# A change to a kernel

A Trainium2 kernel in raw Bass. Each change is traced through the code before it is run; then its result is given, and at the end why.

## The inputs

From the reference program:

~~~python
D_MODEL = 1024
BATCH = 1
SEQ = 512
DEPTH = 2
GRID_W = 64
CTX_LEN = 256
N_EVEN = (DEPTH + 1) // 2
N_ODD = DEPTH // 2
MLA_HEADS = 8
MLA_Q_RANK = 384
MLA_KV_RANK = 256
MLA_NOPE = 64
MLA_ROPE = 32
MLA_V = 64
MLA_QK = MLA_NOPE + MLA_ROPE
GQA_HEADS = 8
GQA_KV_HEADS = 2
GQA_DIM = 64
EVEN_SPLITS = (MLA_Q_RANK, MLA_KV_RANK, MLA_ROPE, GQA_HEADS * GQA_DIM,
               GQA_KV_HEADS * GQA_DIM, GQA_KV_HEADS * GQA_DIM)
EVEN_IN = sum(EVEN_SPLITS)
EVEN_MIX = MLA_HEADS * MLA_V + GQA_HEADS * GQA_DIM
MLSTM_HEADS = 8
MLSTM_QK = 64
MLSTM_V = 128
MLSTM_CONV = 3
MLSTM_CHUNK = 64
ODD_SPLITS = (2 * MLSTM_HEADS * MLSTM_QK, MLSTM_HEADS * MLSTM_V, MLSTM_HEADS * MLSTM_V, 4 * MLSTM_HEADS)
ODD_IN = sum(ODD_SPLITS)
D_FF = 2816
FFN_CONV = 3
Q_BLOCK = 128
ROPE_THETA = 10000.0
EPS = 1e-6
DEPTH_2 = 1
CHUNK = 64
HEAD_DIM = 64
A_HEADS = 4
A_LEFT_CHUNKS = 8
A_BAND = (A_LEFT_CHUNKS + 1) * CHUNK
REL_CLIP = 128
B_HEADS = 4
IDX_HEADS = 4
IDX_DIM = 64
TOPK_MAX = 256
def setup_inputs(seed=0):
    out = dict(first_inputs(seed))
    for name, value in second_inputs(seed + 1).items():
        if name != "x":
            out[name + "_2"] = value
    return out
def setup_inputs(seed=0):
    import zlib
    import numpy as np
    out = dict(_drawn_inputs(seed))
    spreads = {}
    factors = {'norm1_g': 3.468,
     'ffn_conv_b': 6.473,
     'mla_qa_g': 8.0,
     'mla_kva_g': 8.0,
     'mla_q_g': 8.0,
     'mla_k_g': 8.0,
     'gqa_q_g': 8.0,
     'gqa_k_g': 8.0,
     'ml_conv_b': 6.783,
     'ml_out_g': 4.331,
     'g_mix_2': 3.97,
     'qk_gain_a_2': 8.0,
     'rel_bias_2': 8.0,
     'qk_gain_b_2': 8.0,
     'g_idx_k_2': 7.298,
     'conv_b_2': 3.386,
     'lru_ba_2': 36.422,
     'lru_bx_2': 25.45,
     'b_gate_2': 22.596,
     'g_ffn_2': 4.125}
    for name, (base, spread) in spreads.items():
        noise = np.random.default_rng([zlib.crc32(name.encode()), seed]).standard_normal(out[name].shape)
        drawn = base * np.exp(spread * noise) if base else spread * noise
        out[name] = __import__('jax').numpy.asarray(drawn.astype(out[name].dtype))
    for name, factor in factors.items():
        out[name] = (out[name] * factor).astype(out[name].dtype)
    return out
~~~

## The kernel

This version passes the check below. Parts that the changes do not touch are left out, as marked.

~~~python
from contextlib import ExitStack, contextmanager
import numpy as np
import concourse.bass as bass
from concourse import mybir
F32 = mybir.dt.float32
F32R = mybir.dt.float32r
ALU = mybir.AluOpType
ACT = mybir.ActivationFunctionType
AX = mybir.AxisListType
P = 128
D, KD = 1024, 8
LAT, CTX = 512, 256
ALL = LAT + CTX
D_FF, KF = 2816, 22
HIDDEN_PARTS = {0: (8, 8, 6), 1: (11, 11), 2: (11, 11)}
# ... lines 16 to 35 left out
        self.sem, self.base = sem, 0
class Chain:
    def __init__(self, engine, count):
        self.engine, self.count, self.n, self.turn = engine, count, 0, None
    def step(self, instruction):
        instruction.then_inc(self.count.sem, 1)
        self.n += 1
    def sync(self):
        if self.turn is None:
            self.engine.wait_ge(self.count.sem, self.count.base + self.n)
        else:
            i, per = self.turn
            self.engine.wait_ge(self.count.sem, i * per + (self.count.base + self.n))
# ... lines 49 to 57 left out
    def close(self):
        self.count.base += self.n
# ... lines 60 to 80 left out
class Kernel:
    def __init__(self, nc, arrays, stack):
        self.nc, self.d, self.temps = nc, arrays, 0
        sem = lambda name: Count(stack.enter_context(nc.semaphore(name)))
        self.sb = lambda name, shape: stack.enter_context(nc.sbuf_tensor(name, shape, F32))
# ... lines 86 to 95 left out
        for chunk, (name, _, _) in enumerate(self.chunks):
# ... lines 97 to 105 left out
        self.pe_a = sem("pe_a")
        self.pe_b = sem("pe_b")
        self.pe_c = sem("pe_c")
        self.pe_d = sem("pe_d")
        self.act_a = sem("act_a")
        self.act_b = sem("act_b")
        self.act_c = sem("act_c")
        self.dve_a = sem("dve_a")
        self.dve_b = sem("dve_b")
        self.dve_c = sem("dve_c")
        self.dve_d = sem("dve_d")
        self.dve_e = sem("dve_e")
        self.pool_a = sem("pool_a")
        self.norm_scaled = sem("norm_scaled")
        self.norm_high = sem("norm_high")
        self.norm_shifted = sem("norm_shifted")
        self.norm_low = [sem("norm_low_even"), sem("norm_low_odd")]
        self.stored = sem("stored")
        self.dve_chain = sem("dve_chain")
# ... lines 125 to 131 stand in the diff
        self.ones = self.sb("ones", [P, P])
        self.ones64 = self.sb("ones64", [P, P])
        self.c_parts = stack.enter_context(nc.sbuf_tensor("c_parts", [P, KD, 4], F32R))
        self.mod = self.sb("mod", [P, 48, 2])
        self.rinv = self.sb("rinv", [P, ALL])
# ... lines 137 to 139 left out
    def temp(self, name, shape, dtype=F32):
        if self.space is not None and dtype == F32 and \
                self.space_at + int(np.prod(shape[1:])) <= self.space.shape[1]:
            return self.carve(shape)
        self.temps += 1
        return self.nc.sbuf_tensor(f"{name}_{self.temps}", shape, dtype)
    @contextmanager
    def arena(self, tensor):
        names = "p a b c"[:2 * len(tensor.shape) - 1]
        self.space = tensor[:].rearrange(f"{names} -> p ({names[2:]})")
        self.space_at = 0
        yield
        self.space = None
# ... lines 153 to 162 left out
    def activations(self, tokens):
        with self.temp("h_high", [P, KD, tokens], F32R) as self.h_high, \
                self.temp("h_low", [P, KD, tokens], F32R) as self.h_low:
            yield
    @contextmanager
    def split_weights(self):
        with self.temp("w_high", [P, 2, SLOT], F32R) as self.w_high, \
                self.temp("w_low", [P, 2, SLOT], F32R) as self.w_low:
            yield
    def begin_split(self, names, ahead=True):
        first, (start, count, _) = self.first(names[0]), self.plan[names[-1]]
# ... lines 174 to 182 left out
    def split_high(self, act, chunk, i=0):
# ... lines 184 to 189 left out
        self.nc.scalar.activation(self.w_high[:, n % 2, 0:floats], self.ring[:, chunk % RING, 0:floats],
                                  ACT.Copy).then_inc(self.high_ready.sem, 1)
# ... lines 192 to 201 left out
    def parts(self, chunk, kt, cols):
# ... lines 203 to 211 left out
    def feature_products(self, chunk, block):
        w_high, w_low = self.parts(chunk, KD, 256)
        at = slice(block * P, block * P + P)
        return [(w[:, k, at], lambda a, e, h=h, k=k: h[:, k, a:e])
                for k in range(KD) for w, h in ((w_high, self.h_high), (w_high, self.h_low), (w_low, self.h_high))]
    def token_products(self, chunk, t, cols):
        w_high, w_low = self.parts(chunk, KD, cols)
        at = slice(t * P, t * P + P)
        return [(h[:, k, at], w[:, k, :])
                for k in range(KD) for h, w in ((self.h_high, w_high), (self.h_high, w_low), (self.h_low, w_high))]
    def product(self, pe, out, chunk, kt, cols, block, high, low, tokens, i=0, on_tile=None):
# ... lines 223 to 226 left out
        at = slice(block * P, block * P + P)
# ... lines 228 to 239 left out
    def v(self, name, k=0, n=1, rows=P):
        at, _ = VEC[name]
        return self.vec[0:rows, at + k:at + k + n]
# ... lines 243 to 254 left out
    def stream(self, sp, names):
        lo = self.first(names[0]) + RING
        n0, count, _ = self.plan[names[-1]]
        hi = min(n0 + count + RING, len(self.chunks))
        at = lo
# ... lines 260 to 292 left out
        def _(sp):
            sp.dma_start(K.vec[:], K.d["vec"]).then_inc(K.loaded.sem, 16)
            for c in range(RING):
                K.send(sp, c)
            for t, name in ((K.ident[:], "ident"), (K.ones64[:], "ones64"), (K.xT[:], "xT")):
                sp.dma_start(t, K.d[name]).then_inc(K.tokens_loaded.sem, 16)
        @block.vector
        def _(dve):
            nc.vector.memset(K.ones[:], 1.0)
            nc.vector.memset(K.eps[:], EPS)
            dve.wait_ge(K.loaded.sem, 16)
            for c, (name, dim) in enumerate(Q_GAINS):
                nc.vector.tensor_scalar(K.qgain[:, c:c + 1], K.v(name), float(dim) ** -0.5, None, ALU.mult)
            dve.wait_ge(K.act_a.sem, 2)
            nc.vector.tensor_tensor(K.c_parts[:, :, 2:4], silu_c[:], K.c_parts[:, :, 0:2].bitcast(F32), ALU.subtract)
        @block.scalar
        def _(act):
            act.wait_ge(K.loaded.sem, 16)
            nc.scalar.activation(silu_c[:].rearrange("p k c -> p (k c)"), K.v("silu_in", 0, 16),
                                 ACT.Silu).then_inc(K.act_a.sem, 1)
            act.wait_ge(K.act_a.sem, 1)
            nc.scalar.activation(K.c_parts[:, :, 0:2], silu_c[:], ACT.Copy).then_inc(K.act_a.sem, 1)
# ... lines 315 to 319 left out
    first = K.first(name)
    filled, free, turned = K.pe_a, K.free, K.pe_b
    K.begin_split([name], ahead=False)
    with K.temp("mod_rows", [4, 6 * D]) as rows, nc.Block() as block:
        @block.sync
        def _(sp):
            K.stream(sp, [name])
# ... lines 327 to 376 left out
def norm_stage(K, src, dst, nt, tokens, gain, scale=None, shift=None):
    nc = K.nc
    parts = spans(tokens)
# ... lines 380 to 384 left out
        block = stack.enter_context(nc.Block())
# ... lines 386 to 401 left out
        def _(pe):
            for k in range(nt):
                pe.wait_ge(sq_ready.sem, sq_ready.base + k + 1)
                for a, b in parts:
                    mm = nc.tensor.matmul(stat[:, a:b], K.ones[:], sq[:, k % 2, a:b], start=k == 0, stop=k == nt - 1)
                mm.then_inc(stat_used.sem, 1)
# ... lines 408 to 436 left out
        def _(act):
            for k in range(KD):
                if k >= 2:
                    act.wait_ge(stat_used.sem, stat_used.base + k - 1)
                nc.scalar.activation(sq[:, k % 2, :], K.xT[:, k, 0:tokens], ACT.Square).then_inc(sq_ready.sem, 1)
            act.wait_ge(stat_used.sem, stat_used.base + KD)
            nc.scalar.activation(K.rinv[:, 0:tokens], stat[:, 0:tokens], ACT.Sqrt, bias=K.eps[:],
                                 scale=1.0 / D)
        @block.tensor
        def _(pe):
            for k in range(KD):
                pe.wait_ge(sq_ready.sem, sq_ready.base + k + 1)
                for a, b in spans(tokens):
                    mm = nc.tensor.matmul(stat[:, a:b], K.ones[:], sq[:, k % 2, a:b], start=k == 0, stop=k == KD - 1)
                mm.then_inc(stat_used.sem, 1)
# ... lines 452 to 455 left out
        self.K, self.parts, self.gain, self.scale, self.shift, self.y = K, spans(tokens), gain, scale, shift, y
        self.scaled, self.high_done, self.low_done = K.norm_scaled, K.norm_high, K.norm_low
    def wait_tile(self, pe, k):
        low = self.low_done[k % 2]
        pe.wait_ge(low.sem, low.base + k // 2 + 1)
    def act(self, act):
        K = self.K
# ... lines 463 to 478 left out
        K = self.K
# ... lines 480 to 492 left out
        K, nc = self.K, self.K.nc
# ... lines 494 to 522 left out
        for low in self.low_done:
            low.base += KD // 2
def project_stage(K, names, tokens, blocks, store, beside=None, norm=None):
    nc = K.nc
    first = K.first(names[0])
# ... lines 528 to 532 left out
        def _(sp):
            K.stream(sp, names)
        @block.tensor
        def _(pe):
            for b in range(blocks):
                if b >= 4:
                    pe.wait_ge(free[b % 4].sem, free[b % 4].base + b // 4)
                K.product(pe, K.pairs[b % 4], first + b // 2, KD, 256, b % 2, K.h_high, K.h_low,
                          tokens, on_tile=(lambda k: norm.wait_tile(pe, k)) if norm and b == 0 else None
                          ).then_inc(filled.sem, 1)
# ... lines 543 to 571 left out
        def _(pool):
            if norm:
                norm.pool(pool)
            if beside is not None:
                K.split_fresh_low(pool, on=nc.gpsimd)
                for b in range(0, blocks, 2):
                    K.split_low(pool, first + b // 2 + 1, on=nc.gpsimd)
# ... lines 579 to 583 left out
def ffn_up_stage(K, layer, part, tokens, high, low, norm=None):
    nc = K.nc
    name = f"w_up{layer}_{part}"
    first, kt, at = K.first(name), HIDDEN_PARTS[layer][part], sum(HIDDEN_PARTS[layer][:part])
    parts = spans(tokens)
# ... lines 589 to 593 left out
    one = lambda ap: ap.rearrange("p o t -> p (o t)")
    with ExitStack() as stack:
        gate = stack.enter_context(K.temp("gate", [P, 2, ALL]))
        block = stack.enter_context(nc.Block())
        @block.sync
        def _(sp):
            K.stream(sp, [name])
# ... lines 601 to 684 left out
        def _(pool):
            if norm:
                norm.pool(pool)
# ... lines 688 to 701 left out
def residual_split_stage(K, name, high, low, kt, per, tokens, gate, raw=None, ahead=True, stats=True,
                         reload=False):
    nc = K.nc
    first = K.first(name)
    parts = spans(tokens)
    pairs = 3 if stats else 4
# ... lines 708 to 713 left out
        def _(sp):
            if reload:
                sp.dma_start(K.xT[:], K.d["xT"]).then_inc(K.loaded.sem, 16)
            K.stream(sp, [name])
# ... lines 718 to 798 left out
def ffn(K, layer, tokens, gate, gain, scale=None, shift=None):
# ... lines 800 to 811 left out
def heads_stage(K, names, tiles, tokens, tables, rot, norm=None):
    nc = K.nc
    parts = spans(tokens)
# ... lines 815 to 817 left out
    gained, normed, sin_ready = K.dve_a, K.dve_b, K.dve_c
# ... lines 819 to 826 left out
    with ExitStack() as stack:
        sb = lambda name, shape: stack.enter_context(K.temp(name, shape))
# ... lines 829 to 833 left out
        block = stack.enter_context(nc.Block())
        @block.sync
        def _(sp):
            sp.dma_start(trig[:], K.d[tables]).then_inc(K.loaded.sem, 16)
            sp.dma_start(rotm[:], K.d[rot]).then_inc(K.loaded.sem, 16)
            K.stream(sp, names)
# ... lines 840 to 878 left out
        def _(act):
# ... lines 880 to 882 left out
            for j in range(n + 1):
# ... lines 884 to 886 left out
                if j < n:
# ... lines 888 to 891 left out
                    raw = K.pairs[j % 2][0:r, 0:tokens]
# ... lines 893 to 910 left out
        def _(dve):
# ... lines 912 to 915 left out
            for j in range(n + 2):
                if j < n and first_of[tiles[j]["chunk"]] == j:
                    K.split_low(dve, tiles[j]["chunk"] + 1)
                if 1 <= j <= n:
# ... lines 920 to 927 left out
                    to = y1[0:r, b, 0:tokens] if t["rope"] else t["dst"]
# ... lines 929 to 942 left out
        def _(pool):
# ... lines 944 to 947 left out
            for j in range(n):
# ... lines 949 to 951 left out
                pool.wait_ge(normed.sem, normed.base + j + 1)
# ... lines 953 to 969 left out
def token_major_stage(K, names, jobs, ones=None, on_pool=None, ahead=True):
# ... lines 971 to 974 left out
    with nc.Block() as block:
        @block.sync
        def _(sp):
            K.stream(sp, names)
        @block.tensor
        def _(pe):
            for j, (chunk, last, mms, cols, dst) in enumerate(jobs):
# ... lines 982 to 985 left out
                for m, (lhs, rhs) in enumerate(mms):
# ... lines 987 to 989 left out
                    pe.wait_ge(filled.sem, filled.base + j + 1)
                    pe.sem_inc(K.w_used.sem, 1)
        if on_pool is not None:
            block.gpsimd(on_pool)
# ... lines 994 to 999 stand in the diff
            K.split_fresh_high(act)
            for j in range(len(jobs)):
                if starts[j]:
                    act.wait_ge(filled.sem, filled.base + j)
                    K.split_high(act, jobs[j][0] + 1)
# ... lines 1005 to 1007 left out
                nc.scalar.activation(jobs[j][4], source(j), ACT.Copy).then_inc(free[j % 4].sem, 1)
        @block.vector
        def _(dve):
# ... lines 1011 to 1013 left out
            for j in range(len(jobs)):
# ... lines 1015 to 1019 left out
                nc.vector.tensor_copy(jobs[j][4], source(j)).then_inc(free[j % 4].sem, 1)
# ... lines 1021 to 1023 left out
def attention_stage(K, turns, steps_of, stage_q=None, stage_steps=0, stage_on_dve=False):
    nc = K.nc
    scored, transposed, summed = K.pe_a, K.pe_b, K.pe_c
    maxed, copied, out_ready, biased = K.dve_a, K.dve_b, K.dve_c, K.dve_d
    exped, staged = K.act_a, K.pool_a
# ... lines 1029 to 1033 left out
    with ExitStack() as stack:
        sb = lambda name, shape: stack.enter_context(K.temp(name, shape))
        width = max(s["nk"] for s in probe)
        prob, probT = sb("prob", [P, 2, width]), sb("probT", [P, 2, width])
        scores = sb("scores", [P, 2, width]) if with_bias else None
        stats = sb("stats", [P, 3, 4])
        block = stack.enter_context(nc.Block())
# ... lines 1041 to 1046 left out
        if stage_q is not None and not stage_on_dve:
            @block.gpsimd
            def _(pool):
                pool.sem_inc(scored.sem, 1)
                chain = Chain(pool, K.pool_chain)
                with chain.loop(turns, stage_steps) as i:
                    pool.wait_ge(scored.sem, i * n + (scored.base + 1))
                    stage_q(nc.gpsimd, chain, i).then_inc(staged.sem, 1)
                chain.close()
        lead = 0 if stage_q is None else 1
        @block.tensor
        def _(pe):
            def body(i):
                steps = steps_of(i)
                if stage_q is not None:
                    pe.wait_ge(staged.sem, i + (staged.base + 1))
                for m in range(n + 2):
# ... lines 1064 to 1078 left out
                    if 1 <= m <= n:
                        j = m - 1
                        pe.wait_ge(exped.sem, i * n + (exped.base + j + 1))
# ... lines 1082 to 1086 left out
        def _(act):
            def body(i):
                for m, s in enumerate(steps_of(i)):
                    act.wait_ge(maxed.sem, i * n + (maxed.base + m + 1))
                    lo = s["keys"][0][0]
                    src = scores[:, m % 2, 0:s["nk"]] if with_bias else K.pairs[m % 2][:, lo:lo + s["nk"]]
                    nc.scalar.activation(prob[:, m % 2, 0:s["nk"]], src, ACT.Exp, bias=stats[:, 0, m % 4:m % 4 + 1],
                                         accum_out=stats[:, 1, m % 4:m % 4 + 1]).then_inc(exped.sem, 1)
            loop(act, body)
        @block.vector
        def _(dve):
            chain = Chain(dve, K.dve_chain)
            if stage_on_dve:
                dve.sem_inc(scored.sem, 1)
            def body(i):
                if stage_on_dve:
                    dve.wait_ge(scored.sem, i * n + (scored.base + 1))
                    stage_q(nc.vector, chain, i).then_inc(staged.sem, 1)
                steps = steps_of(i)
                for m in range(n + 2):
                    if m < n:
                        s = steps[m]
                        dve.wait_ge(scored.sem, i * n + (scored.base + lead + m + 1))
                        lo = s["keys"][0][0]
                        src = K.pairs[m % 2][:, lo:lo + s["nk"]]
                        if with_bias:
                            to = scores[:, m % 2, 0:s["nk"]]
                            chain.step(nc.vector.tensor_tensor(to, src, s["bias"], ALU.add))
                            chain.sync()
                            src = to
                        nc.vector.tensor_reduce(stats[:, 0, m % 4:m % 4 + 1], src, AX.X, ALU.max,
                                                negate=True).then_inc(maxed.sem, 1)
                    if 1 <= m <= n:
                        j = m - 1
                        dve.wait_ge(transposed.sem, i * n + (transposed.base + j + 1))
                        nk = steps[j]["nk"]
                        nc.vector.tensor_copy(probT[:, j % 2, 0:nk], pt[:, 0:nk]).then_inc(copied.sem, 1)
# ... lines 1124 to 1132 left out
            else:
                with chain.loop(turns, n * (2 if with_bias else 1) + (stage_steps if stage_on_dve else 0)) as i:
                    body(i)
            chain.close()
    for c in (transposed, summed, maxed, copied, out_ready, exped):
        c.base += n * turns
# ... lines 1139 to 1144 stand in the diff
    width = tiles_t * P
    with nc.Block() as block:
        @block.tensor
        def _(pe):
            for k in range(tiles_k):
                if k >= 4:
                    pe.wait_ge(free[k % 4].sem, free[k % 4].base + k // 4)
                for t in range(tiles_t):
                    mm = nc.tensor.transpose(K.pairs[k % 4][:, t * P:t * P + P], src[:, t, k * P:k * P + P], K.ident[:])
                mm.then_inc(filled.sem, 1)
        @block.scalar
        def _(act):
            for k in range(0, tiles_k, 2):
                act.wait_ge(filled.sem, filled.base + k + 1)
                nc.scalar.activation(dst[:, k, 0:width], K.pairs[k % 4][:, 0:width], ACT.Copy).then_inc(free[k % 4].sem, 1)
        @block.vector
        def _(dve):
            for k in range(1, tiles_k, 2):
                dve.wait_ge(filled.sem, filled.base + k + 1)
                nc.vector.tensor_copy(dst[:, k, 0:width], K.pairs[k % 4][:, 0:width]).then_inc(free[k % 4].sem, 1)
    filled.base += tiles_k
    for s in range(4):
        free[s].base += len(range(s, tiles_k, 4))
def mix0(K):
# ... lines 1169 to 1180 stand in the diff
                return "dve", lambda chain, ps: nc.vector.tensor_copy(low[:, b, :], ps[:, 0:ALL])
            with K.temp("normed", [P, 3, ALL]) as y:
                project_stage(K, ["w_att_lo"], ALL, 6, store, norm=Norm(K, ALL, K.v("norm1_0", 0, 8), 1, 0, y))
            first = K.first("w_att_gqa")
            tiles = []
            for b in range(6):
                tiles.append(dict(
# ... lines 1188 to 1198 stand in the diff
        norm_stage(K, low[:, 3:5, :], low[:, 3:5, :], 2, ALL, K.v("kva_g", 0, 2))
        gq, gkv = K.first("w_qb"), K.first("w_kvb")
        tiles = []
        for h in range(8):
            tiles.append(dict(
                chunk=gq + h // 4, rows=96, sums=K.ones[0:96, 0:96], scale=1 / 96, rope=True, gain=K.qgain[0:96, 0:1],
                mms=[(K.slot(gq + h // 4, 3, 384)[:, k, h % 4 * 96:h % 4 * 96 + 96], lambda a, e, k=k: low[:, k, a:e]) for k in range(3)],
                dst=qT[0:96, h, :]))
        for h in range(8):
            tiles.append(dict(
                chunk=gkv, rows=96, sums=K.ones[0:96, 0:96], scale=1 / 96, rope=True, gain=K.v("mk_g", rows=96),
                mms=[(K.slot(gkv, 2, 768)[:, k, h * 96:h * 96 + 96], lambda a, e, k=k: low[:, 3 + k, a:e])
                     for k in range(2)] + [(K.ident[:, 0:96], lambda a, e: low[:, 5, a:e])],
                dst=kT[:, h, :]))
        heads_stage(K, ["w_qb", "w_kvb"], tiles, ALL, "trig_mla", "rot_mla")
# ... lines 1214 to 1276 stand in the diff
def gate_stage(K, keysT, floorT, top, norm):
    nc = K.nc
    g = K.first("w_ml_gate")
    w_parts = K.parts(g, KD, P)
    K.begin_split(["w_ml_gate"])
    R = 64
    with ExitStack() as stack:
        sb = lambda name, shape: stack.enter_context(K.temp(name, shape))
        gi, gx, soft, run = (sb(n, [R, ALL]) for n in ("gi", "gx", "soft", "run"))
        zero, high = sb("zero", [R, ALL]), sb("high", [R, ALL])
        block = stack.enter_context(nc.Block())
        @block.sync
        def _(sp):
            K.stream(sp, ["w_ml_gate"])
        @block.tensor
        def _(pe):
# ... lines 1293 to 1301 left out
            mm.then_inc(K.pe_a.sem, 1)
            pe.wait_ge(K.dve_b.sem, K.dve_b.base + 1)
            for t in range(6):
                mm = nc.tensor.transpose(K.pairs[2][:, t * R:t * R + R], gi[:, t * P:t * P + P], K.ident[0:R, 0:R])
            mm.then_inc(K.pe_b.sem, 1)
            pe.wait_ge(K.act_b.sem, K.act_b.base + 1)
            for t in range(4):
                mm = nc.tensor.transpose(K.pairs[3][:, t * R:t * R + R], soft[:, t * P:t * P + P], K.ident[0:R, 0:R])
            mm.then_inc(K.pe_b.sem, 1)
        @block.scalar
        def _(act):
# ... lines 1313 to 1316 left out
            act.wait_ge(K.dve_a.sem, K.dve_a.base + 1)
# ... lines 1318 to 1321 left out
            nc.scalar.activation(soft[:], soft[:], ACT.Ln, bias=K.ones[0:R, 0:1]).then_inc(K.act_a.sem, 1)
            act.wait_ge(K.dve_c.sem, K.dve_c.base + 1)
            nc.scalar.activation(soft[:, 0:LAT], gx[:, 0:LAT], ACT.Exp, scale=-1.0).then_inc(K.act_b.sem, 1)
            chain.close()
        @block.vector
        def _(dve):
# ... lines 1328 to 1332 left out
            dve.wait_ge(K.pe_a.sem, K.pe_a.base + 1)
# ... lines 1334 to 1362 left out
        def _(pool):
            norm.pool(pool)
# ... lines 1365 to 1367 left out
def conv_qk_stage(K, qT, kT):
    nc = K.nc
    first = K.first("w_ml_qk")
# ... lines 1371 to 1374 left out
    with ExitStack() as stack:
        buf = stack.enter_context(K.temp("buf", [P, 2, ALL]))
        block = stack.enter_context(nc.Block())
        @block.sync
        def _(sp):
            K.stream(sp, ["w_ml_qk"])
        @block.tensor
        def _(pe):
            for b in range(8):
                if b >= 4:
                    pe.wait_ge(conved.sem, conved.base + b - 3)
                K.product(pe, K.pairs[b % 4], first + b // 2, KD, 256, b % 2, K.h_high, K.h_low,
                          parts_of(b)[-1][1]).then_inc(done.sem, 1)
# ... lines 1388 to 1405 left out
        def _(dve):
            chain = Chain(dve, K.dve_chain)
            K.split_fresh_low(dve)
            for b in range(8):
# ... lines 1410 to 1412 left out
                ps = K.pairs[b % 4]
# ... lines 1414 to 1426 left out
def mlstm_stage(K, qT, kT, keysT, floorT, top, val, sig, yT):
    nc = K.nc
    spread, scored, summed, turned = K.pe_a, K.pe_b, K.pe_c, K.pe_d
    weighed, rooted = K.act_a, K.act_b
    mixed, read, normed, diag_ready, out_ready = K.dve_a, K.dve_b, K.dve_c, K.dve_d, K.dve_e
    staged = K.pool_a
    order = [4, 5, 0, 1, 2, 3]
    one = lambda ap: ap.rearrange("p o t -> p (o t)")
    beyond = lambda s, d: (0, LAT) if s >= 4 else (((s + 1) * P, LAT) if d == 0 else (0, s * P))
    with ExitStack() as stack:
        sb = lambda name, shape: stack.enter_context(K.temp(name, shape))
# ... lines 1438 to 1440 left out
        prob = sb("prob", [P, 2, 6, LAT])
# ... lines 1442 to 1445 left out
        block = stack.enter_context(nc.Block())
        @block.sync
        def _(sp):
            sp.dma_start(causal[:], K.d["causal"]).then_inc(K.loaded.sem, 16)
# ... lines 1450 to 1597 left out
        sb = lambda name, shape: outer.enter_context(K.temp(name, shape))
        keysT, floorT, top = sb("keysT", [P, 6, 64]), sb("floorT", [P, 4, 64]), sb("top", [64, LAT])
        qT, kT, sig = sb("qT", [P, 4, LAT]), sb("kT", [P, 4, ALL]), sb("sig", [P, 8, LAT])
        val = sb("val", [P, 6, 8, 129])
# ... lines 1602 to 1627 left out
    jobs = [(t, h) for t in range(1, 4) for h in range(4)]
    with K.temp("rl", [P, 2, LAT]) as rl, nc.Block() as block:
        @block.sync
        def _(sp):
            sp.dma_start(rel[:], K.d["rel"]).then_inc(K.loaded.sem, 16)
        @block.tensor
        def _(pe):
            for j, (t, h) in enumerate(jobs):
                if j >= 4:
                    pe.wait_ge(relus.sem, relus.base + j - 3)
                nc.tensor.matmul(K.pairs[j % 4][:, 0:P * (t + 1)], iqT[:, h, t * P:t * P + P],
                                 ikT[:, 0:P * (t + 1)], start=True, stop=True).then_inc(dots.sem, 1)
        @block.scalar
        def _(act):
            for j, (t, h) in enumerate(jobs):
                act.wait_ge(dots.sem, dots.base + j + 1)
                if j >= 2:
                    act.wait_ge(added.sem, added.base + j - 1)
                nc.scalar.activation(rl[:, j % 2, 0:P * (t + 1)], K.pairs[j % 4][:, 0:P * (t + 1)],
                                     ACT.Relu).then_inc(relus.sem, 1)
# ... lines 1648 to 1678 left out
        nk = P * (t + 1)
        score = pen[:, t, 0:nk]
        for _ in range(TOPK // 8):
# ... lines 1682 to 1691 left out
        sb = lambda name, shape: stack.enter_context(K.temp(name, shape))
# ... lines 1693 to 1695 left out
        block = stack.enter_context(nc.Block())
        @block.sync
        def _(sp):
            K.stream(sp, ["w2_lru"])
# ... lines 1700 to 1786 left out
    first = K.first("w2_merge")
# ... lines 1788 to 1790 left out
    bank = lambda c: K.pairs[c // 2][:, 512 * (c % 2):512 * (c % 2) + LAT]
    with ExitStack() as stack:
        sb = lambda name, shape: stack.enter_context(K.temp(name, shape))
        sg, part = sb("sg", [P, 3, LAT]), sb("part", [P, LAT])
        block = stack.enter_context(nc.Block())
        @block.sync
        def _(sp):
            K.stream(sp, ["w2_merge"])
# ... lines 1799 to 1876 left out
        sb = lambda name, shape: outer.enter_context(K.temp(name, shape))
# ... lines 1878 to 1881 left out
        first = K.first("w2_heads")
# ... lines 1883 to 1941 left out
def store_stage(K, tokens=LAT):
    with K.nc.Block() as block:
        @block.sync
        def _(sp):
            sp.dma_start(K.d["out"], K.xT[:, :, 0:tokens]).then_inc(K.stored.sem, 16)
            sp.wait_ge(K.stored.sem, 16)
def build(nc, arrays):
    with ExitStack() as stack:
        K = Kernel(nc, arrays, stack)
# ... lines 1951 to 1964 left out
        both = np.stack([left.reshape(k, n // P, P), right.reshape(k, n // P, P)], 2)
        return pack(both.reshape(k, 2 * n), 256)
    def put_ffn(layer, up, down):
        at = 0
# ... lines 1969 to 2016 left out
    both = np.concatenate([pair(gt[:, :D], gt[:, D:2 * D]), pair(gt[:, 2 * D:], a["w_branch_2"][0])], 1)
# ... lines 2018 to 2022 left out
        at, n = VEC[name]
# ... lines 2024 to 2071 left out
        col = np.tile(np.arange(64), rows).astype(np.float32)
        nf = dim // 4
        inv = (np.float32(10000.0) ** (-np.arange(nf, dtype=np.float32) / nf)).astype(np.float32)
# ... lines 2075 to 2095 left out
    inv = (1.0 / (np.float32(10000.0) ** (np.arange(0, 64, 2, dtype=np.float32) / 64))).astype(np.float32)
# ... lines 2097 to 2113 left out
~~~

## The check

Each version is built for the chip and then run in the instruction-level simulator with its race detector on. The run must end, and the outputs must be finite and agree with the reference within bounds. A version can fail by a data race, a semaphore race, a deadlock, NaN or inf, wrong values, a read of memory that it has not written, or a refusal by the build. The simulator fills memory that was never written with NaN and refuses most reads of bytes that still belong to an earlier tile. The race detector takes semaphore waits and drains, with what follows from them, as order. Queue order serves between TensorE's matmuls and transposes, except in the row-tile case below; on another engine it does not order a compute instruction's write after an earlier compute instruction's read, whatever the distance. It also counts as data races, when nothing orders them, two engines on one PSUM bank and 32-partition quadrant, reads included; two matmuls from different row tiles of one tiling mode into one bank and quadrant; and two Pool instructions in which different Q7 cores both read or both write the same 16 partitions, the cores being counted from each operand's start partition. A wait on an engine's compute instruction covers its earlier compute instructions. Most reads of SBUF or PSUM bytes last written under another tensor's name are refused, padding included.

## Change 1, to the kernel above

~~~diff
--- before.py
+++ after.py
@@ -125,7 +125,8 @@
         self.act_chain = sem("act_chain")
         self.pool_chain = sem("pool_chain")
         self.free = [sem(f"psum_free{s}") for s in range(4)]
-        self.pairs = [stack.enter_context(nc.psum_tensor(f"pair{i}", [P, 1024], F32)) for i in range(4)]
+        self.psum = stack.enter_context(nc.psum_tensor("pair", [P, 4096], F32))
+        self.pairs = [self.psum[:, 1024 * i:1024 * i + 1024] for i in range(4)]
         self.xT = self.sb("xT", [P, KD, ALL])
         self.vec = self.sb("vec", [P, NVEC])
         self.ident = self.sb("ident", [P, P])
@@ -994,6 +995,8 @@
         def source(j):
             ps = K.pairs[j % 4][:, 0:jobs[j][3]]
             shape = jobs[j][4].shape
+            if len(shape) == 4:
+                return ps.rearrange("p (g a c) -> p g a c", g=shape[1], a=shape[2])
             return ps.rearrange("p (h c) -> p h c", h=shape[1]) if len(shape) == 3 else ps
         @block.scalar
         def _(act):
@@ -1139,6 +1142,224 @@
     scored.base += n * turns + lead
     if stage_q is not None:
         staged.base += turns
+UNITS = 16
+STEPS = 7
+PEAKS = 7
+def attend_stage(K, qT, kT, gqT, gkT, val, mixT, ident_r):
+    nc = K.nc
+    scored, probed, rowed, weighted = K.pe_a, K.pe_b, K.pe_c, K.pe_d
+    highs, exped, row_ready = K.act_a, K.act_b, K.act_c
+    maxed, normed, ones_ready, topped, ctx_normed = K.dve_a, K.dve_b, K.dve_c, K.dve_d, K.dve_e
+    lows = K.pool_a
+    peaks_after = {2: (0,), 3: (1, 2), 4: (3, 4), 5: (5, 6)}
+    gqa = lambda u: u < 8
+    data = lambda u: (slice(64 * (u % 2), 64 * (u % 2) + 64) if gqa(u) else slice(0, 96))
+    aug = lambda u: 0 if gqa(u) and u % 2 else 96
+    deep = lambda u: P if gqa(u) and u % 2 else 97
+    new_keys = lambda u: not gqa(u) or u % 4 < 2
+    query = lambda u: gqT[data(u), u // 2, :] if gqa(u) else qT[:, u - 8, :]
+    keys = lambda u: gkT[data(u), u // 4, :] if gqa(u) else kT[:, u - 8, :]
+    staged = lambda u: sum(1 + new_keys(w) for w in range(u + 1))
+    def values(u, c):
+        pair = 4 + u // 4 if gqa(u) else (u - 8) // 2
+        return val[:, pair, c, 64 * (u % 2):64 * (u % 2) + P]
+    rows_of = lambda u: slice(64 * (u % 2), 64 * (u % 2) + 64)
+    sums_of = lambda u: slice(64 - 64 * (u % 2), P - 64 * (u % 2))
+    tile_of = lambda u: 4 + u // 2 if gqa(u) else (u - 8) // 2
+    peak = lambda u, n: K.psum[:, 512 * ((PEAKS * u + n) % 3):512 * ((PEAKS * u + n) % 3) + 512]
+    scores = lambda g: K.psum[:, 1536 + 512 * (g % 2):2048 + 512 * (g % 2)]
+    out_lat = lambda u: K.psum[:, 2560 + 512 * (u % 2):3072 + 512 * (u % 2)]
+    out_ctx = lambda u: K.psum[:, 3584 + 256 * (u % 2):3840 + 256 * (u % 2)]
+    with ExitStack() as stack:
+        split = lambda name: stack.enter_context(nc.sbuf_tensor(name, [P, 2, ALL], F32R))
+        q_high, q_low, k_high, k_low = (split(n) for n in ("q_high", "q_low", "k_high", "k_low"))
+        top = stack.enter_context(nc.sbuf_tensor("top_score", [P, 2, 6], F32R))
+        parts = stack.enter_context(K.temp("part_score", [P, 2, 8]))
+        prob = stack.enter_context(K.temp("prob", [P, 3, LAT]))
+        inv = stack.enter_context(K.temp("inv", [P, ALL]))
+        block = stack.enter_context(nc.Block())
+        @block.tensor
+        def _(pe):
+            def peak_piece(u, n):
+                b, r = u % 2, data(u)
+                if n == 0:
+                    pe.wait_ge(highs.sem, highs.base + staged(u))
+                if PEAKS * u + n >= 3:
+                    pe.wait_ge(maxed.sem, maxed.base + PEAKS * u + n - 2)
+                if n < 3:
+                    first = (4, 0, 2)[n]
+                    jobs = [(first, 0, LAT, ALL), (first + 1, CTX, LAT, ALL)]
+                else:
+                    jobs = [(n - 3, 0, 0, LAT)]
+                for t, at, a, e in jobs:
+                    mm = nc.tensor.matmul(peak(u, n)[:, at:at + e - a], q_high[r, b, t * P:t * P + P],
+                                          k_high[r, b, a:e], start=True, stop=True)
+                mm.then_inc(scored.sem, 1)
+            def top_row(u):
+                pe.wait_ge(topped.sem, topped.base + u + 1)
+                for t in range(6):
+                    mm = nc.tensor.matmul(K.psum[0:1, t * P:t * P + P], top[:, u % 2, t:t + 1], ident_r[:],
+                                          start=True, stop=True)
+                mm.then_inc(rowed.sem, 1)
+            def score_step(u, s):
+                g, b, r = STEPS * u + s, u % 2, slice(0, deep(u))
+                if s == 0:
+                    pe.wait_ge(row_ready.sem, row_ready.base + u + 1)
+                    pe.wait_ge(lows.sem, lows.base + u + 1)
+                if g >= 2:
+                    pe.wait_ge(exped.sem, exped.base + g - 1)
+                jobs = [(s, 0, LAT, 0)] if s < 6 else [(4, LAT, ALL, 0), (5, LAT, ALL, CTX)]
+                for c, a, e, at in jobs:
+                    to, ks = scores(g)[:, at:at + e - a], slice(c * P, c * P + P)
+                    nc.tensor.matmul(to, k_high[r, b, ks], q_high[r, b, a:e], start=True, stop=False)
+                    nc.tensor.matmul(to, k_high[r, b, ks], q_low[r, b, a:e], start=False, stop=False)
+                    mm = nc.tensor.matmul(to, k_low[r, b, ks], q_high[r, b, a:e], start=False, stop=True)
+                mm.then_inc(probed.sem, 1)
+            def value_step(u, s):
+                g = STEPS * u + s
+                if s == 0 and u >= 2:
+                    pe.wait_ge(normed.sem, normed.base + u - 1)
+                if s == 6 and u >= 2 and u % 2 == 0:
+                    pe.wait_ge(ctx_normed.sem, ctx_normed.base + u // 2)
+                pe.wait_ge(exped.sem, exped.base + g + 1)
+                if s < 6:
+                    mm = nc.tensor.matmul(out_lat(u), values(u, s), prob[:, g % 3, :], start=s == 0, stop=s == 5)
+                else:
+                    for n, c in enumerate((4, 5)):
+                        mm = nc.tensor.matmul(out_ctx(u), values(u, c), prob[:, g % 3, n * CTX:n * CTX + CTX],
+                                              start=n == 0, stop=n == 1)
+                mm.then_inc(weighted.sem, 1)
+            pe.wait_ge(ones_ready.sem, ones_ready.base + 1)
+            for n in range(PEAKS):
+                peak_piece(0, n)
+            top_row(0)
+            for u in range(UNITS):
+                for s in range(STEPS):
+                    score_step(u, s)
+                    if s >= 2:
+                        value_step(u, s - 2)
+                    if u + 1 < UNITS:
+                        for n in peaks_after.get(s, ()):
+                            peak_piece(u + 1, n)
+                if u + 1 < UNITS:
+                    top_row(u + 1)
+                value_step(u, 5)
+                value_step(u, 6)
+        @block.scalar
+        def _(act):
+            def stage_high(u):
+                if new_keys(u):
+                    nc.scalar.activation(k_high[data(u), u % 2, :], keys(u), ACT.Copy).then_inc(highs.sem, 1)
+                nc.scalar.activation(q_high[data(u), u % 2, :], query(u), ACT.Copy).then_inc(highs.sem, 1)
+            def place_row(u):
+                act.wait_ge(rowed.sem, rowed.base + u + 1)
+                nc.scalar.activation(q_high[aug(u):aug(u) + 1, u % 2, :], K.psum[0:1, 0:ALL],
+                                     ACT.Copy).then_inc(row_ready.sem, 1)
+            act.wait_ge(ones_ready.sem, ones_ready.base + 1)
+            stage_high(0)
+            place_row(0)
+            for u in range(UNITS):
+                for s in range(STEPS):
+                    g = STEPS * u + s
+                    act.wait_ge(probed.sem, probed.base + g + 1)
+                    if g >= 3:
+                        act.wait_ge(weighted.sem, weighted.base + g - 2)
+                    nc.scalar.activation(prob[:, g % 3, :], scores(g), ACT.Exp).then_inc(exped.sem, 1)
+                    if s == 0 and u + 1 < UNITS:
+                        if u > 0:
+                            act.wait_ge(probed.sem, probed.base + STEPS * u)
+                        if u + 1 == 9:
+                            act.wait_ge(ones_ready.sem, ones_ready.base + 2)
+                        stage_high(u + 1)
+                if u + 1 < UNITS:
+                    place_row(u + 1)
+        @block.vector
+        def _(dve):
+            chain = Chain(dve, K.dve_chain)
+            nc.vector.memset(k_high[64:96, 0, :].bitcast(F32), 0.0)
+            nc.vector.memset(k_low[64:97, 0, :].bitcast(F32), 0.0)
+            nc.vector.memset(q_high[64:96, 0, :].bitcast(F32), 0.0)
+            nc.vector.memset(q_low[64:97, 0, :].bitcast(F32), 0.0)
+            nc.vector.memset(k_high[96:97, 0, :].bitcast(F32), 1.0)
+            chain.step(nc.vector.memset(k_high[0:64, 1, :].bitcast(F32), 0.0))
+            chain.sync()
+            nc.vector.memset(k_high[0:1, 1, :].bitcast(F32), 1.0)
+            nc.vector.memset(k_low[0:64, 1, :].bitcast(F32), 0.0)
+            nc.vector.memset(q_high[0:64, 1, :].bitcast(F32), 0.0)
+            nc.vector.memset(q_low[0:64, 1, :].bitcast(F32), 0.0).then_inc(ones_ready.sem, 1)
+            def reduce_max(u, n):
+                dve.wait_ge(scored.sem, scored.base + PEAKS * u + n + 1)
+                if n == 0:
+                    to, src = top[:, u % 2, 4:6], peak(u, n).rearrange("p (a c) -> p a c", a=2)
+                elif n < 3:
+                    to, src = parts[:, u % 2, 2 * n - 2:2 * n], peak(u, n).rearrange("p (a c) -> p a c", a=2)
+                else:
+                    to, src = parts[:, u % 2, n + 1:n + 2], peak(u, n)
+                nc.vector.tensor_reduce(to, src, AX.X, ALU.max, negate=True).then_inc(maxed.sem, 1)
+            def join_max(u):
+                dve.wait_ge(maxed.sem, maxed.base + PEAKS * u + PEAKS)
+                nc.vector.tensor_tensor(top[:, u % 2, 0:4], parts[:, u % 2, 0:4], parts[:, u % 2, 4:8],
+                                        ALU.min).then_inc(topped.sem, 1)
+            def invert_lat(u, a, e):
+                chain.step(nc.vector.reciprocal(inv[rows_of(u), a:e], out_lat(u)[sums_of(u), a:e]))
+            def scale_lat(u):
+                chain.sync()
+                nc.vector.tensor_tensor(mixT[rows_of(u), tile_of(u), 0:LAT], out_lat(u)[rows_of(u), :],
+                                        inv[rows_of(u), 0:LAT], ALU.mult).then_inc(normed.sem, 1)
+            def invert_ctx(u):
+                chain.step(nc.vector.reciprocal(inv[rows_of(u), LAT:ALL], out_ctx(u)[sums_of(u), :]))
+            def scale_ctx(u):
+                return nc.vector.tensor_tensor(mixT[rows_of(u), tile_of(u), LAT:ALL], out_ctx(u)[rows_of(u), :],
+                                               inv[rows_of(u), LAT:ALL], ALU.mult)
+            for n in range(PEAKS):
+                reduce_max(0, n)
+            join_max(0)
+            for u in range(UNITS + 1):
+                ahead, pair_done = u + 1 < UNITS, u > 0 and u % 2 == 0
+                if u > 0:
+                    dve.wait_ge(weighted.sem, weighted.base + STEPS * u)
+                    invert_lat(u - 1, 0, CTX)
+                    invert_lat(u - 1, CTX, LAT)
+                if u == 8:
+                    dve.wait_ge(probed.sem, probed.base + STEPS * u)
+                    nc.vector.memset(k_high[96:97, 1, :].bitcast(F32), 1.0)
+                    nc.vector.memset(k_low[96:97, 1, :].bitcast(F32), 0.0)
+                    nc.vector.memset(q_low[96:97, 1, :].bitcast(F32), 0.0).then_inc(ones_ready.sem, 1)
+                if ahead:
+                    reduce_max(u + 1, 0)
+                if u > 0:
+                    scale_lat(u - 1)
+                if ahead:
+                    reduce_max(u + 1, 1)
+                    reduce_max(u + 1, 2)
+                if pair_done:
+                    invert_ctx(u - 2)
+                if ahead:
+                    reduce_max(u + 1, 3)
+                if pair_done:
+                    invert_ctx(u - 1)
+                if ahead:
+                    for n in range(4, PEAKS):
+                        reduce_max(u + 1, n)
+                    join_max(u + 1)
+                if pair_done:
+                    chain.sync()
+                    scale_ctx(u - 2)
+                    scale_ctx(u - 1).then_inc(ctx_normed.sem, 1)
+            chain.close()
+        @block.gpsimd
+        def _(pool):
+            for u in range(UNITS):
+                pool.wait_ge(highs.sem, highs.base + staged(u))
+                b, r = u % 2, data(u)
+                if new_keys(u):
+                    nc.gpsimd.tensor_tensor(k_low[r, b, :], keys(u), k_high[r, b, :].bitcast(F32), ALU.subtract)
+                nc.gpsimd.tensor_tensor(q_low[r, b, :], query(u), q_high[r, b, :].bitcast(F32),
+                                        ALU.subtract).then_inc(lows.sem, 1)
+    for c, n in ((scored, PEAKS * UNITS), (probed, STEPS * UNITS), (rowed, UNITS), (weighted, STEPS * UNITS),
+                 (highs, staged(UNITS - 1)), (exped, STEPS * UNITS), (row_ready, UNITS), (maxed, PEAKS * UNITS),
+                 (normed, UNITS), (lows, UNITS), (ones_ready, 2), (topped, UNITS), (ctx_normed, UNITS // 2)):
+        c.base += n
 def untoken_stage(K, src, dst, tiles_k, tiles_t):
     nc = K.nc
     filled, free = K.pe_a, K.free
@@ -1169,12 +1390,14 @@
     nc = K.nc
     with ExitStack() as outer:
         sb = lambda name, shape: outer.enter_context(K.temp(name, shape))
-        val = sb("val", [P, 6, 640])
+        val = sb("val", [P, 6, 6, 192])
+        ident_r = outer.enter_context(nc.sbuf_tensor("ident_r", [P, P], F32R))
         low = sb("low", [P, KD, ALL])
         gqT, gkT = K.xT[:, 0:4, :], K.xT[:, 4:6, :]
         with K.split_weights(), K.activations(ALL):
-            ada_stage(K, 0)
-            stats_stage(K, ALL)
+            with K.arena(low):
+                ada_stage(K, 0)
+                stats_stage(K, ALL)
             def store(b):
                 if b % 2 == 0:
                     return "act", lambda act, ps: nc.scalar.activation(low[:, b, :], ps[:, 0:ALL], ACT.Copy)
@@ -1188,11 +1411,11 @@
                     chunk=first + b // 2, rows=P, sums=K.ones64[:], scale=1 / 64, rope=True,
                     mms=K.feature_products(first + b // 2, b % 2),
                     gain=K.qgain[:, 1:2] if b < 4 else K.v("gk_g"), dst=gqT[:, b, :] if b < 4 else gkT[:, b - 4, :]))
-            with K.arena(low[:, 6:8, :]):
+            with K.arena(val[:, 0:4]):
                 heads_stage(K, ["w_att_gqa"], tiles, ALL, "trig_gqa", "rot_gqa")
             g = K.first("w_gv")
             token_major_stage(K, ["w_gv"], [
-                (g, t == 5, K.token_products(g, t, P), P, val[:, t, 512:640]) for t in range(6)], ahead=False)
+                (g, t == 5, K.token_products(g, t, P), P, val[:, 4:6, t, 0:64]) for t in range(6)], ahead=False)
         inner = outer.enter_context(ExitStack())
         qT, kT = (inner.enter_context(K.temp(n, [96, 8, ALL])) for n in ("qT", "kT"))
         norm_stage(K, low, low, 3, ALL, K.v("qa_g", 0, 3))
@@ -1214,63 +1437,20 @@
         g = K.first("w_va")
         token_major_stage(K, ["w_va"], [
             (g, t == 5, [(low[:, 3 + k, t * P:t * P + P], K.slot(g, 2, 512)[:, k, :]) for k in range(2)],
-             512, val[:, t, 0:512]) for t in range(6)], ahead=False)
-        mixed = low[:].rearrange("p k t -> p (k t)").rearrange("p (t c) -> p t c", t=6)
-        order = [0, 1, 2, 3, 4, 5]
-        with K.temp("qs", [P, 4, ALL]) as qs, K.temp("ks", [P, ALL]) as ks:
-            one = lambda ap: ap.rearrange("p o t -> p (o t)")
-            def step(t, q, key, v, col, out):
-                lat = t < 4
-                return dict(q=q, col=col, nk=ALL if lat else CTX, out=out,
-                            keys=[(0, key(0, LAT)), (LAT, key(LAT, ALL))] if lat else [(0, key(LAT, ALL))],
-                            v=[v(c) for c in (range(6) if lat else range(4, 6))])
-            def mla_steps(i):
-                steps = []
-                for b in range(2):
-                    for t in order:
-                        steps.append(step(
-                            t, qs[0:96, b, t * P:t * P + P],
-                            lambda a, e, b=b: one(kT[:, bass.ds(i * 2 + b, 1), a:e]),
-                            lambda c: val[:, c, bass.ds(i * 128, 128)],
-                            lambda at, b=b: slice(at + 64 * b, at + 64 * b + 64),
-                            mixed[:, t, bass.ds(i * 128 + b * 64, 64)]))
-                return steps
-            def mla_stage(engine, chain, i):
-                return engine.tensor_copy(qs[0:96, 0:2, :], qT[0:96, bass.ds(i * 2, 2), :])
-            attention_stage(K, 4, mla_steps, mla_stage)
-            def gqa_steps(i):
-                steps = []
-                for b in range(2):
-                    for half in range(2):
-                        for t in order:
-                            steps.append(step(
-                                t, qs[:, 2 * b + half, t * P:t * P + P],
-                                lambda a, e: ks[:, a:e],
-                                lambda c: val[:, c, 512:640],
-                                lambda at: bass.ds(i * 64 + at, 64),
-                                mixed[:, t, bass.ds(i * 256 + (512 + b * 128 + half * 64), 64)]))
-                return steps
-            def gqa_stage(engine, chain, i):
-                chain.step(engine.tensor_copy(ks[:], one(gkT[:, bass.ds(i, 1), :])))
-                for half in range(2):
-                    r = slice(64 * half, 64 * half + 64)
-                    chain.sync()
-                    op = engine.tensor_copy(qs[r, half::2, :], gqT[r, bass.ds(i * 2, 2), :])
-                    if half == 0:
-                        chain.step(op)
-                return op
-            with nc.Block() as block:
-                @block.vector
-                def _(dve):
-                    for half in range(2):
-                        nc.vector.memset(qs[64 - 64 * half:128 - 64 * half, half::2, :], 0.0)
-            attention_stage(K, 2, gqa_steps, gqa_stage, 2, stage_on_dve=True)
+             512, val[:, 0:4, t, :].rearrange("p g (a c) -> p g a c", c=64)[:, :, 0::2, :]) for t in range(6)], ahead=False)
+        with nc.Block() as block:
+            @block.vector
+            def _(dve):
+                nc.vector.memset(val[:, :, :, 64:128].rearrange("p g t c -> p (g t) c"), 1.0)
+            @block.scalar
+            def _(act):
+                nc.scalar.activation(ident_r[:], K.ident[:], ACT.Copy)
+                nc.scalar.activation(val[:, 4:6, :, 128:192], val[:, 4:6, :, 0:64], ACT.Copy)
+        attend_stage(K, qT, kT, gqT, gkT, val, low, ident_r)
         inner.close()
-        with K.temp("mixT", [P, KD, ALL]) as mixT, K.split_weights(), K.activations(ALL):
-            untoken_stage(K, mixed, mixT, KD, 6)
-            with K.arena(low):
-                residual_split_stage(K, "w_att_out", K.h_high, K.h_low, KD, 2, ALL, 2, raw=lambda k: mixT[:, k, :],
-                                     ahead=False, reload=True)
+        with K.split_weights(), K.activations(ALL):
+            residual_split_stage(K, "w_att_out", K.h_high, K.h_low, KD, 2, ALL, 2, raw=lambda k: low[:, k, :],
+                                 ahead=False, reload=True)
 def layer0(K):
     mix0(K)
     ffn(K, 0, ALL, 5, K.v("norm2_0", 0, 8), scale=4, shift=3)
~~~

### Trace

1. Hunks in order.
 - PSUM becomes one [P, 4096] tensor, and `K.pairs` become column views of it.
 - `source(j)` gains a 4-D branch.
 - `attend_stage` is new. It takes eight PSUM banks, four F32R split buffers, `top`, `parts`, three `prob` slots and `inv`, on thirteen counts.
 - `mix0`: `val` becomes [P,6,6,192], `ident_r` is added, and `ada_stage` and `stats_stage` run in `arena(low)`. The `w_att_gqa` arena moves to `val[:, 0:4]`.
 - `attention_stage` and `untoken_stage` are no longer called here, and the output projection reads `low` directly.

2. Views. `[1024*i : 1024*i+1024]` keeps two whole banks per pair. Printed users only slice them, so addresses are unchanged.

3. `val` layout. Each row holds 64 values, 64 ones, 64 values.
 - For `w_va`, 192 splits into three 64s and `0::2` picks places 0 and 2. The destination is [P,4,2,64] = 512 columns, matching `ps` under g=4, a=2.
 - For `w_gv`, `val[:, 4:6, t, 0:64]` is [P,2,64] = 128 columns.
 - The following block fills 64:128 with ones and copies 0:64 to 128:192 for pairs 4 and 5. DVE and ACT touch disjoint bytes there.
 - `values(u,c)` is [v, ones] for even u and [ones, v] for odd u. That agrees with `rows_of` and `sums_of`.
 - u=5 gives tile 6, rows 64:128, column 832. The old formula with i=1, b=0, half=1 gives 512+256+64 = 832.

4. Arenas and space. `low` holds 8·768 = 6144 floats and `mod_rows` needs 6·1024 = 6144, so `<=` admits it. The body of `carve` is left out. `val` grows by 12800 bytes and `ident_r` adds 512, while `mixT` (24576) and the separate `mod_rows` (24576) go. The attend temps are about 33.9 KB, against about 27.7 KB for the old ones, but the split weights and activations are closed then. A total cannot be formed.

5. Operand rows.
 - Even GQA: data 0:64, zeros 64:96, row 96; `deep` is 97.
 - Odd GQA: row 0, zeros 1:64, data 64:128; `deep` is 128.
 - MLA: data 0:96, row 96; `deep` is 97.
 - The extra row is 1 in `k_high`, 0 in `k_low` and `q_low`, and −max in `q_high`. The three products therefore add −max exactly once.
 - Is any contracted row unwritten? Buffer 0 is covered by the first memsets. Buffer 1 row 96 for u=9 is set at `if u == 8`, after `probed` reaches 56. ACT waits for `ones_ready` 2 before `stage_high(9)`, and `row_ready` carries that to PE.
 - The overlap of `k_high[0:64,1]` with `k_high[0:1,1]` is ordered by `chain.sync()`.

6. Maxima. Piece 0 covers tiles 4, 5 over context keys, into `top[4:6]`. Pieces 1 and 2 cover tiles 0..3 over context keys, into `parts[0:4]`. Pieces 3..6 cover the same tiles over latent keys, into `parts[4:8]`. The values are negated, so `ALU.min` joins them. Rounding of the maximum cancels between numerator and the ones-sum.

7. Peak banks 0..2. Piece i=7u+n waits for `maxed` ≥ i−2, so piece i−3 has been read: i=3 waits for 1; i=7 for 5; i=111 for 109.
 - The row tiles differ between even (0:64) and odd (64:128) GQA units, so queue order alone would not serve. The same wait goes through a DVE read of the earlier piece and closes it.
 - `top_row` writes partition 0 in banks 0 and 1 after `topped`, which follows all seven maxima.
 - Can peaks of u+2 overwrite the row before ACT reads it? `score_step(u+1,0)` waits for `row_ready` ≥ u+2 first.

8. Score banks 3, 4. Score g waits for `exped` ≥ g−1, hence exp g−2 is done. The two jobs at s=6 share a bank, but the first group ends before the second `start`. The Trainium skill's PSUM page says such a start clears bits, not data.

9. Output banks. `out_lat` uses 5 and 6; `value_step(u,0)` waits for `normed` ≥ u−1, which means unit u−2 is scaled. Both `out_ctx` halves lie in bank 7. DVE reads it only when u is even, after `weighted` ≥ 7u. PE's write for that even u waits for `ctx_normed` ≥ u/2: 1 at u=2, 7 at u=14, and the eighth at DVE trip 16. No bank is shared by two engines unordered.

10. `prob`: exp g waits for `weighted` ≥ g−2, so value g−3 is done. Values are issued in ascending g, with (u,5) and (u,6) before the next unit's values.

11. Refilling splits. `stage_high(u+1)` follows `probed` ≥ 7u, so unit u−1 no longer uses that buffer. Pool waits for `highs`: 2, 4, 5, 6, 8 for u=0..4, equal to the k and q increments. Could Pool units 7 and 8 collide? Unit 7 starts at partition 64 (cores 0..3), while unit 8 reaches 64:96 with cores 4 and 5. `stage_high(8)` follows exp(7,0), that follows score(7,0), and that follows `lows` ≥ 8. Unit 7 is finished.

12. Same-engine write after read on DVE.
 - `inv` latent columns of u−1 were last read by `scale_lat(u-3)`. `weighted` ≥ 7u includes value(u−1,0), whose PE wait was `normed` ≥ u−2.
 - Context columns follow from the earlier `ctx_normed` wait inside value(u−2,6).
 - `parts` and `top` are reused after two units. The new `scored` wait covers PE's older `topped` wait and its row matmuls.
 - Reciprocals are followed by `chain.sync()`.

13. Deadlock. First trip: PE does peaks 0, DVE reduces and joins, PE makes the row, ACT places it, scores start. Middle u=8: DVE needs `weighted` 56, issued in PE trip 7. It then serves peaks 9, which `top_row(9)` awaits; value(8,6) awaits `ctx_normed` 4, from the end of DVE trip 8, and that trip needs only those peaks. ACT's wait for `ones_ready` 2 needs only 56 values and 56 scores. Last: `weighted` 112 comes from value(15,6). No cycle appears.

14. Bases: 112, 112, 16, 112 on PE; `staged(15)`, 112, 16 on ACT; 112, 16, 2, 16, 8 on DVE; 16 on Pool. Each equals the increments counted.

15. Legality. Start partitions are 0, 64 or 96, and moving widths at most 512. GpSimd has only SBUF operands; each DVE instruction has at most one PSUM input. Memsets into F32R buffers go through `.bitcast(F32)` with 0 or 1, and `tensor_reduce` with max writes F32R. The Trainium skill does not say whether a builder check objects to either; no printed line shows a refusal.

16. Weighing: no fault was followed to failure. The riskiest access is the row written over peak banks 0 and 1, closed by `pe.wait_ge(row_ready.sem, row_ready.base + u + 1)`. What remains is a builder objection to F32R producers, or unprinted `carve` and space. The forecast is a pass.

Verdict before the run: it passes the check (chance of passing: 77 in 100).

### Result

The version passed the check. It also gave the right result on a Trainium2 chip.

## Why change 1 passed

A near version failed with a data race:

~~~text
PsumBankConflict: PSUM bank conflict (core 0): DVE READ(pair) and the earlier PE WRITE(pair) both use PSUM bank 1, partitions 0-31, and nothing orders them: the earlier instruction is PE instruction #1354 and engine DVE is only synchronized with PE instructions through #1353.
Prior Instruction I-2495 :  PE Matmult out=[dt.float32@pair_set+768:[[4096, 128], [1, 256]]] in=[dt.float32r@k_high_set+512:[[1536, 64], [1, 256]], dt.float32r@q_high_set+640:[[1536, 64], [1, 128]]] start_tensor_calc=True stop_tensor_calc=True tile_size=(64, 128) tile_position=(0, 0)  update:S[pe_a]++1
[cut]
~~~

From that version to this one (the hunks that bear on the fault; 6 others are left out):

~~~diff
--- before.py
+++ after.py
@@ -1166,5 +1167,5 @@
     sums_of = lambda u: slice(64 - 64 * (u % 2), P - 64 * (u % 2))
     tile_of = lambda u: 4 + u // 2 if gqa(u) else (u - 8) // 2
-    peak = lambda n: K.psum[:, 768 * (n % 2):768 * (n % 2) + 768]
+    peak = lambda u, n: K.psum[:, 512 * ((PEAKS * u + n) % 3):512 * ((PEAKS * u + n) % 3) + 512]
     scores = lambda g: K.psum[:, 1536 + 512 * (g % 2):2048 + 512 * (g % 2)]
     out_lat = lambda u: K.psum[:, 2560 + 512 * (u % 2):3072 + 512 * (u % 2)]
@@ -1179,23 +1181,21 @@
         @block.tensor
         def _(pe):
-            def max_tile(u, n):
-                t, b, r = first_max[n], u % 2, data(u)
+            def peak_piece(u, n):
+                b, r = u % 2, data(u)
                 if n == 0:
                     pe.wait_ge(highs.sem, highs.base + staged(u))
-                if 6 * u + n >= 2:
-                    pe.wait_ge(maxed.sem, maxed.base + 6 * u + n - 1)
-                to = peak(n)
-                if t >= 4:
-                    at = 512 if n % 2 == 0 else 0
-                    mm = nc.tensor.matmul(to[:, at:at + CTX], q_high[r, b, t * P:t * P + P], k_high[r, b, LAT:ALL],
-                                          start=True, stop=True)
+                if PEAKS * u + n >= 3:
+                    pe.wait_ge(maxed.sem, maxed.base + PEAKS * u + n - 2)
+                if n < 3:
+                    first = (4, 0, 2)[n]
+                    jobs = [(first, 0, LAT, ALL), (first + 1, CTX, LAT, ALL)]
                 else:
-                    cut = LAT if n % 2 == 0 else CTX
-                    for a, e in ((0, cut), (cut, ALL)):
-                        mm = nc.tensor.matmul(to[:, a:e], q_high[r, b, t * P:t * P + P], k_high[r, b, a:e],
-                                              start=True, stop=True)
+                    jobs = [(n - 3, 0, 0, LAT)]
+                for t, at, a, e in jobs:
+                    mm = nc.tensor.matmul(peak(u, n)[:, at:at + e - a], q_high[r, b, t * P:t * P + P],
+                                          k_high[r, b, a:e], start=True, stop=True)
                 mm.then_inc(scored.sem, 1)
             def top_row(u):
-                pe.wait_ge(maxed.sem, maxed.base + 6 * u + 6)
+                pe.wait_ge(topped.sem, topped.base + u + 1)
                 for t in range(6):
                     mm = nc.tensor.matmul(K.psum[0:1, t * P:t * P + P], top[:, u % 2, t:t + 1], ident_r[:],
@@ -1220,4 +1220,6 @@
                 if s == 0 and u >= 2:
                     pe.wait_ge(normed.sem, normed.base + u - 1)
+                if s == 6 and u >= 2 and u % 2 == 0:
+                    pe.wait_ge(ctx_normed.sem, ctx_normed.base + u // 2)
                 pe.wait_ge(exped.sem, exped.base + g + 1)
                 if s < 6:
@@ -1287,24 +1289,36 @@
             nc.vector.memset(q_low[0:64, 1, :].bitcast(F32), 0.0).then_inc(ones_ready.sem, 1)
             def reduce_max(u, n):
-                t = first_max[n]
-                dve.wait_ge(scored.sem, scored.base + 6 * u + n + 1)
-                at = 0 if t < 4 or n % 2 else 512
-                nc.vector.tensor_reduce(top[:, u % 2, t:t + 1], peak(n)[:, at:at + (ALL if t < 4 else CTX)], AX.X,
-                                        ALU.max, negate=True).then_inc(maxed.sem, 1)
-            def invert(u, a, e):
-                src = out_lat(u)[sums_of(u), a:e] if a < LAT else out_ctx(u)[sums_of(u), a - LAT:e - LAT]
-                chain.step(nc.vector.reciprocal(inv[rows_of(u), a:e], src))
-            def scale_out(u, a, e):
+                dve.wait_ge(scored.sem, scored.base + PEAKS * u + n + 1)
+                if n == 0:
+                    to, src = top[:, u % 2, 4:6], peak(u, n).rearrange("p (a c) -> p a c", a=2)
+                elif n < 3:
+                    to, src = parts[:, u % 2, 2 * n - 2:2 * n], peak(u, n).rearrange("p (a c) -> p a c", a=2)
+                else:
+                    to, src = parts[:, u % 2, n + 1:n + 2], peak(u, n)
+                nc.vector.tensor_reduce(to, src, AX.X, ALU.max, negate=True).then_inc(maxed.sem, 1)
+            def join_max(u):
+                dve.wait_ge(maxed.sem, maxed.base + PEAKS * u + PEAKS)
+                nc.vector.tensor_tensor(top[:, u % 2, 0:4], parts[:, u % 2, 0:4], parts[:, u % 2, 4:8],
+                                        ALU.min).then_inc(topped.sem, 1)
+            def invert_lat(u, a, e):
+                chain.step(nc.vector.reciprocal(inv[rows_of(u), a:e], out_lat(u)[sums_of(u), a:e]))
+            def scale_lat(u):
                 chain.sync()
-                src = out_lat(u)[rows_of(u), :] if a < LAT else out_ctx(u)[rows_of(u), :]
-                return nc.vector.tensor_tensor(mixT[rows_of(u), tile_of(u), a:e], src, inv[rows_of(u), a:e], ALU.mult)
-            for n in range(6):
+                nc.vector.tensor_tensor(mixT[rows_of(u), tile_of(u), 0:LAT], out_lat(u)[rows_of(u), :],
+                                        inv[rows_of(u), 0:LAT], ALU.mult).then_inc(normed.sem, 1)
+            def invert_ctx(u):
+                chain.step(nc.vector.reciprocal(inv[rows_of(u), LAT:ALL], out_ctx(u)[sums_of(u), :]))
+            def scale_ctx(u):
+                return nc.vector.tensor_tensor(mixT[rows_of(u), tile_of(u), LAT:ALL], out_ctx(u)[rows_of(u), :],
+                                               inv[rows_of(u), LAT:ALL], ALU.mult)
+            for n in range(PEAKS):
                 reduce_max(0, n)
+            join_max(0)
             for u in range(UNITS + 1):
-                ahead = u + 1 < UNITS
+                ahead, pair_done = u + 1 < UNITS, u > 0 and u % 2 == 0
                 if u > 0:
                     dve.wait_ge(weighted.sem, weighted.base + STEPS * u)
-                    invert(u - 1, 0, CTX)
-                    invert(u - 1, CTX, LAT)
+                    invert_lat(u - 1, 0, CTX)
+                    invert_lat(u - 1, CTX, LAT)
                 if u == 8:
                     dve.wait_ge(probed.sem, probed.base + STEPS * u)
~~~

The easiest place to break is the `peak` area, where PE fills scores while DVE still reduces earlier ones. Here each piece owns one bank: `peak = lambda u, n: K.psum[:, 512 * ((PEAKS * u + n) % 3)...`. The wait `maxed.base + PEAKS * u + n - 2` holds piece i until DVE has read piece i−3, the last one in that bank.

The near version had `K.psum[:, 768 * (n % 2):768 * (n % 2) + 768]`. Its two slots cover columns 0–767 and 768–1535, so both reach into bank 1 (512–1023). Its wait, `6 * u + n - 1`, released tile n after tile n−2 was read, so tile n−1 could still be under reduction.

The message names the PE write at column 768, 256 wide, with `q_high_set+640`, which is tile 5 in an odd slot (likely n = 1; `first_max` is not printed). The DVE read is likely n = 0: tile 4 at 512–767, also bank 1. DVE is synchronized only through PE #1353; the write is #1354. The addresses are disjoint but the bank is shared.

The rule is in the message and on the skill's PSUM page: engines must be ordered by bank and quadrant, not by address. Bank 7's halves have the same shape; `ctx_normed` guards them. The message does not show whether the near version was exposed there.

The trace in hindsight. The forecast was right. Step 7 decided it: "Piece i=7u+n waits for `maxed` ≥ i−2, so piece i−3 has been read" recounts correctly, and three whole banks make that enough. Step 9 closes the other shared bank, 7, through `ctx_normed`. Step 16 called the `top_row` write the riskiest; the near failure lay in the peak pieces, which step 7 had closed.

Step 4 is false in "`val` grows by 12800 bytes": 6·6·192 − 6·640 = 3072 floats, so 12288 bytes; 12800 is that plus `ident_r`'s 512.

Step 4 also rested on `carve`, which is left out, and formed no space total. The passing result settles that doubt, and step 15's about a builder objection to the F32R writes by memset and `tensor_reduce`.

To carry over. When PSUM is recut into slots that are not whole 2 KiB banks, list the banks each slot touches. Then check that each write is ordered against every other engine's access to the same quadrants of those banks, not just the last read of the same slot.
